# A change to a kernel

A Trainium2 kernel in raw Bass. Each change is traced through the code before it is run; then its result is given, and at the end why.

## The inputs

From the reference program:

~~~python
D_MODEL = 2048
BATCH = 1
SEQ = 512
DEPTH = 2
SSM_WIDTH = D_MODEL // 2
SSM_GROUP = 16
SSM_GROUPS = SSM_WIDTH // SSM_GROUP
SSM_STATE = 64
ATTN_WIDTH = D_MODEL - SSM_WIDTH
HEAD_DIM = 64
ATTN_HEADS = ATTN_WIDTH // (2 * HEAD_DIM)
MIX_WIDTH = SSM_WIDTH + ATTN_WIDTH
IN_WIDTH = 2 * SSM_WIDTH + 4 * ATTN_WIDTH
ROPE_THETA = 10000.0
Q_BLOCK = 128
NORM_EPS = 1e-6
DT_MIN = 1e-3
DT_MAX = 1e-1
DEPTH_2 = 1
GDN_HEADS = 8
GDN_DK = 128
GDN_DV = 128
GDN_CONV = 4
GDN_CHUNK = 64
GDN_QK = GDN_HEADS * GDN_DK
GDN_V = GDN_HEADS * GDN_DV
GDN_CONV_CH = 2 * GDN_QK + GDN_V
SWA_HEADS = 16
SWA_KV_HEADS = 4
SWA_HEAD_DIM = 64
SWA_WINDOW = 128
SWA_BLOCK = 128
SWA_Q = SWA_HEADS * SWA_HEAD_DIM
SWA_KV = SWA_KV_HEADS * SWA_HEAD_DIM
REL_BUCKETS = 32
REL_MAX_DIST = 128
EPS = 1e-6
IN_SPLITS = (GDN_QK, GDN_QK, GDN_V, GDN_V, GDN_HEADS, GDN_HEADS,
             SWA_Q, SWA_KV, SWA_KV, SWA_Q, D_MODEL, D_MODEL)
IN_COLS = sum(IN_SPLITS)
_first_inputs = second_inputs
def setup_inputs(seed=0):
    out = dict(first_inputs(seed))
    for name, value in second_inputs(seed + 1).items():
        if name != "x":
            out[name + "_2"] = value
    return out
def setup_inputs(seed=0):
    import zlib
    import numpy as np
    out = dict(_drawn_inputs(seed))
    spreads = {}
    factors = {'norm_g': 8.0,
     'ssm_a_re': 64.0,
     'ssm_a_im': 59.024,
     'ssm_b_re': 64.0,
     'ssm_b_im': 64.0,
     'ssm_c_re': 64.0,
     'ssm_c_im': 64.0,
     'ssm_log_step': 64.0,
     'b_glu': 8.0,
     'lam_q1': 5.209,
     'lam_k1': 8.0,
     'lam_q2': 8.0,
     'lam_k2': 2.944,
     'sub_g': 8.0,
     'a_log_2': 3.468,
     'gdn_norm_gain_2': 3.532}
    for name, (base, spread) in spreads.items():
        noise = np.random.default_rng([zlib.crc32(name.encode()), seed]).standard_normal(out[name].shape)
        drawn = base * np.exp(spread * noise) if base else spread * noise
        out[name] = __import__('jax').numpy.asarray(drawn.astype(out[name].dtype))
    for name, factor in factors.items():
        out[name] = (out[name] * factor).astype(out[name].dtype)
    return out
~~~

## The kernel

This version passes the check below. Parts that the changes do not touch are left out, as marked.

~~~python
import math
from contextlib import ExitStack
import numpy as np
import concourse.bass as bass
from concourse import mybir
F32 = mybir.dt.float32
I32 = mybir.dt.int32
ALU = mybir.AluOpType
ACT = mybir.ActivationFunctionType
AX = mybir.AxisListType.X
P = 128
D = 2048
T = 512
KT = D // P
TT = T // P
HALF = 1024
HT = HALF // P
EPS = 1e-6
NEG = -1e30
MAGIC = 12582912.0
GROUPS, GROUP, STATE = 64, 16, 64
STEPS = 4
CHUNKS = T // STEPS
PAIRS = GROUPS // 2
PB = 4
NTEMP = 11
GH = 8
CH = 64
SW_W = 384
def constants():
# ... lines 31 to 42 left out
    parts["iota"] = np.broadcast_to(i[None, :], (P, P))
    parts["later"] = np.broadcast_to((i[None, :] > 0), (P, P))
    half = 32
    freq = np.float32(10000.0) ** (-(np.arange(half, dtype=np.float32)) / np.float32(half))
    cols = np.zeros((P, 4), np.float32)
# ... lines 48 to 53 stand in the diff
    d = np.clip(dist, 0, 127)
    large = 16 + (np.log(np.maximum(d, 1).astype(np.float32) / np.float32(16.0))
                  / np.float32(math.log(8.0)) * np.float32(16)).astype(np.int32)
    bucket = np.where(d < 16, d, np.minimum(large, 31))
# ... lines 58 to 68 left out
class Queue:
    def __init__(self, sem):
        self.sem, self.count, self.steps, self.reached = sem, 0, [], {}
    def wait(self, needs):
        for need in needs:
            if need is None:
                continue
            if isinstance(need, list):
                self.wait(need)
                continue
            sem, value = need
            if value > 0 and self.reached.get(id(sem), 0) < value:
                self.reached[id(sem)] = value
                self.steps.append(lambda e, s=sem, v=value: e.wait_ge(s, v))
    def do(self, emit, *needs, signal=True):
        self.wait(needs)
# ... lines 85 to 88 left out
        self.steps.append(lambda e: emit(e).then_inc(self.sem, 1))
        return (self.sem, self.count)
    def seq(self, emit, *needs):
        return self.do(emit, self.now(), *needs)
    def now(self):
        return (self.sem, self.count)
# ... lines 95 to 97 left out
class Slot:
    def __init__(self, ap, free, sem=None):
        self.ap, self.free, self.sem, self.loads, self.tok = ap, list(free), sem, 0, None
# ... lines 101 to 105 left out
    def give(self, slot, *readers):
        slot.free = [r for r in readers if r is not None]
        self.slots.append(slot)
def interleave(main, filler, per=1):
    acc = 0.0
    alive = True
    for _ in main:
        acc += per
        while alive and acc >= 1:
            acc -= 1
            try:
                next(filler)
            except StopIteration:
                alive = False
    for _ in filler:
        pass
# ... lines 122 to 124 left out
def build(nc, d, out, at, ncols):
    ctx = ExitStack()
    with ctx:
# ... lines 128 to 131 left out
        def sb(name, shape, dt=F32, c=ctx):
            return c.enter_context(nc.sbuf_tensor(name, shape, dt))
        PE, V, A, G, S = (Queue(sem(n)) for n in ("pe_done", "vec_done", "act_done", "pool_done", "sp_done"))
        def fence():
            return [PE.now(), V.now(), A.now(), G.now()]
        def dma(q, dst, src, s, count, *needs):
            q.wait(needs)
            q.steps.append(lambda e: e.dma_start(dst, src, allow_slow_non_contiguous=True).then_inc(s, 16))
# ... lines 140 to 154 left out
        aux_banks = Pool([Slot(b, []) for b in banks[3:]])
        wslots = Pool([Slot(wring[:, i, :, :], [], sem(f"w_landed{i}")) for i in range(4)])
        temps = Pool([Slot(tring[:, i, :], [], sem(f"temp_landed{i}")) for i in range(NTEMP)])
        def K(name, n=None):
            a, w = at[name]
            return const[:, a:a + (n or w)]
        def col(i):
            a, _ = at["cols"]
            return const[:, a + i:a + i + 1]
# ... lines 164 to 166 left out
        ident, eps = K("ident"), col(2)
        def mm(o, l, r, start, stop, *needs, signal=True):
            return PE.do(lambda e: e.matmul(o, l, r, start=start, stop=stop), *needs, signal=signal)
        def tr(o, i, idn, *needs, signal=True):
            return PE.do(lambda e: e.transpose(o, i, idn), *needs, signal=signal)
        def act(o, i, f, *needs, bias=0.0, scale=1.0, accum=None):
            return A.seq(lambda e: e.activation(o, i, f, bias=bias, scale=scale, accum_out=accum), *needs)
        def tt(o, a, b, op, *needs, q=None):
            return (q or V).seq(lambda e: e.tensor_tensor(o, a, b, op), *needs)
        def ts(o, a, s1, s2, op0, op1, *needs, q=None):
            if s2 is None:
                return (q or V).seq(lambda e: e.tensor_scalar(o, a, s1, None, op0), *needs)
            return (q or V).seq(lambda e: e.tensor_scalar(o, a, s1, s2, op0, op1), *needs)
        def stt(o, a, s, b, op0, op1, *needs):
            return V.seq(lambda e: e.scalar_tensor_tensor(out=o, in0=a, scalar=s, in1=b, op0=op0, op1=op1), *needs)
        def cp(o, a, *needs, q=None):
            return (q or V).seq(lambda e: e.tensor_copy(o, a), *needs)
        M, AD, SU = ALU.mult, ALU.add, ALU.subtract
# ... lines 185 to 189 left out
        def vec(dst, src):
            v_n[0] += 16
            dma(A, dst, src, v_sem, v_n[0])
        B_ADA, NORM, BGLU, FIN = 0, 48, 64, 80
# ... lines 194 to 226 left out
        def project(w, kt, n0, n, rhs, need, use):
            blocks = [load(w, k0, 8, n0, n) for k0 in range(0, kt, 8)]
            for j in range(n // P):
                bank = gemm_banks.take()
                for k in range(kt):
# ... lines 232 to 237 stand in the diff
            for blk in blocks:
                wslots.give(blk, tok)
        def project_tokens(w, kt, n0, n, lhs, need, use):
            blocks = [load(w, k0, 8, n0, n) for k0 in range(0, kt, 8)]
            for j in range(TT):
                bank = gemm_banks.take()
                for k in range(kt):
# ... lines 245 to 250 stand in the diff
            for blk in blocks:
                wslots.give(blk, tok)
        t_cact = [act(cact[:, i, :], cact[:, i, :], ACT.Silu, t_vec) for i in range(2)]
# ... lines 254 to 281 left out
        def inverse_root(tiles, over, scale, pool=None):
# ... lines 283 to 303 left out
        for j in range(TT):
            for k0 in range(0, KT, 4):
                bank = aux_banks.take()
                for k in range(4):
                    f = (k0 + k) * P
                    src = regions[1][:, 4 * j:4 * j + 4, :].rearrange("p k t -> p (k t)")[:, f:f + P]
                    t = tr(bank.ap[:, k * P:(k + 1) * P], src, ident, (x_sem[j], 16), t_const, bank.free)
# ... lines 311 to 316 left out
        cosT = sb("cosT", [P, T], c=first)
        sinT = sb("sinT", [P, T], c=first)
        posi = temps.take()
        p_sem = sem("positions_landed")
        t_pos = dma(A, posi.ap.bitcast(I32), bass.AP(d["positions"].tensor, 0, [[0, P], [1, T]]), p_sem, 16)
        TWO_PI = 2 * math.pi
        C1 = 6.28125
# ... lines 324 to 346 stand in the diff
        t_lam = []
        for l in range(2):
            li = 0.8 - 0.6 * math.exp(-0.3 * l)
            o = 4 * l
            for n in range(2):
                tt(lamv[:, l, 2 * n, :], lamv[:, l, 2 * n, :], lamv[:, l, 2 * n + 1, :], M, t_vec)
                t = V.seq(lambda e, l=l, n=n, o=o: e.reduce_sum(small[:, o + n:o + n + 1], lamv[:, l, 2 * n, :], AX))
                t = act(small[:, o + n:o + n + 1], small[:, o + n:o + n + 1], ACT.Exp, t)
            tt(small[:, o + 2:o + 3], small[:, o:o + 1], small[:, o + 1:o + 2], SU, t)
# ... lines 356 to 358 left out
        def modulated_norm(l, xT, hT, need):
            saves[0] += 16
            dma(A, x_saved.rearrange("k p t -> p k t"), xT[:, :, :], save_sem, saves[0], need)
            r = inverse_root([(xT[:, k, :], need) for k in range(KT)], ones[:, :], 1.0 / D)
            toks = []
            for k in range(KT):
                t = tt(hT[:, k, :], xT[:, k, :], r.ap, M, r.tok, need)
                toks.append(act(hT[:, k, :], hT[:, k, :], ACT.Identity, t, t_mod[l],
                                bias=mod[:, l, k:k + 1], scale=mod[:, l, 16 + k:17 + k]))
# ... lines 368 to 388 left out
        def block_one(l, xT, hT, t_in):
            layer_mem = ExitStack()
            with layer_mem:
                ysT, yT = xT[:, 0:HT, :], xT[:, HT:KT, :]
                low, high = (v.rearrange("p k t -> p (k t)") for v in (ysT, yT))
                U = low.rearrange("c (q g s p) -> c q g s p", q=PAIRS, g=2, s=STEPS)
                Y = low.rearrange("c (k s x) -> c k s x", k=HT, s=STEPS)
                UT = high.rearrange("p (q c) -> p q c", q=PAIRS)
# ... lines 397 to 400 left out
                t_ya, t_ys, t_ut, t_yT = [None] * HT, [None] * HT, [], []
                def u_products(n0):
                    toks = []
                    q0 = n0 // 32
# ... lines 405 to 410 left out
                    for qa in range(q0, q0 + 8, 4):
# ... lines 412 to 417 left out
                        t_ut.append(t)
                def beside_states():
                    for n0 in range(256, HALF, 256):
                        yield from u_products(n0)
                    for h0 in range(0, HT, 2):
                        def keep_z(j, bank, tok):
                            t_ya[h0 + j] = swish(yaT[:, h0 + j, :], bank, tok, start)
                            gemm_banks.give(bank, t_ya[h0 + j])
                        yield from project(w_in, KT, 5 * HALF + h0 * P, 256, lambda k: hT[:, k, :], t_h, keep_z)
# ... lines 427 to 433 stand in the diff
                    behind.append((modulation(2, mslots, 1), 3))
                att_mem = ExitStack()
                with att_mem:
                    start = fence()
                    qkv = [dict(q=sb(f"q{l}{b}", [P, 2, T], c=att_mem), k=sb(f"k{l}{b}", [P, 2, T], c=att_mem),
# ... lines 439 to 441 left out
                    def pair_products(h0):
                        b = qkv[(h0 // 2) % 2]
                        free = b["free"]
                        b["t"] = []
                        def rotate(dst):
                            def use(j, bank, tok):
                                x, y = temps.take(), temps.take()
                                tt(x.ap, bank.ap[:, :], cosT[:, :], M, tok, x.free, t_rope)
                                for s in range(4):
                                    a, z = 32 * s, 32 * (s ^ 1)
                                    t = tt(y.ap[z:z + 32, :], bank.ap[a:a + 32, :], sinT[a:a + 32, :], M, y.free)
                                gemm_banks.give(bank, t)
                                t = tt(dst[:, j, :], x.ap, y.ap, AD, t, free, q=G)
                                temps.give(x, t)
                                temps.give(y, t)
                                b["t"].append(t)
                            return use
                        def keep_v(j, bank, tok):
                            t = cp(b["v"][:, j, :], bank.ap[:, 0:256], tok, free)
                            gemm_banks.give(bank, t)
                            b["t"].append(t)
                        c0 = h0 * P
                        yield from project(w_in, KT, 2 * HALF + c0, 256, lambda k: hT[:, k, :], t_h, rotate(b["q"]))
                        yield from project(w_in, KT, 3 * HALF + c0, 256, lambda k: hT[:, k, :], t_h, rotate(b["k"]))
                        yield from project_tokens(w_in, KT, 4 * HALF + c0, 256, lambda k, j: hT[:, k, j * P:(j + 1) * P], t_h, keep_v)
                    def attention(h0):
# ... lines 468 to 470 left out
                        for hh in range(2):
                            w_t, w_ready, turn = wT[hh], [], []
                            for i in range(TT):
                                L = (i + 1) * P
                                st = temps.take()
                                es = []
                                for m in range(2):
                                    r = 64 * m
                                    bank = aux_banks.take()
                                    t = mm(bank.ap[:, 0:L], b["q"][r:r + 64, hh, i * P:(i + 1) * P], b["k"][r:r + 64, hh, 0:L],
                                           True, True, ready, bank.free)
                                    tt(bank.ap[:, L - P:L], bank.ap[:, L - P:L], K("causal"), AD, t)
                                    o = 4 * m
                                    V.seq(lambda e, st=st, o=o, bank=bank, L=L: e.reduce_max(st.ap[:, o:o + 1], bank.ap[:, 0:L], AX), st.free)
                                    t = ts(st.ap[:, o + 1:o + 2], st.ap[:, o:o + 1], -0.125, None, M, None)
                                    e_ = temps.take()
# ... lines 487 to 494 stand in the diff
                                temps.give(e1, t)
                                temps.give(st, t)
                                if turn:
                                    turn.pop()()
                                def turn_w(e0=e0, t=t, i=i, L=L):
                                    bank = aux_banks.take()
                                    for kt in range(i + 1):
                                        tp = tr(bank.ap[:, kt * P:(kt + 1) * P], e0.ap[:, kt * P:(kt + 1) * P], ident, t, bank.free)
                                    temps.give(e0, tp)
# ... lines 504 to 527 left out
                    def glu():
                        wg = d["w_glu"][l]
                        for n0 in range(0, HALF, 256):
                            kept = {}
                            def hold(name):
                                def use(j, bank, tok):
                                    n = n0 // P + j
                                    s = temps.take()
                                    if name == "b":
                                        t = act(s.ap, bank.ap[:, :], ACT.Sigmoid, tok, s.free, t_vec,
                                                bias=vecs[:, l, BGLU + 8 + n:BGLU + 9 + n])
                                        gemm_banks.give(bank, t)
                                        s.tok = t
                                        kept["b", j] = s
                                    elif name == "z":
                                        t = swish(s.ap, bank, tok, s.free)
                                        gemm_banks.give(bank, t)
                                        sb_ = kept["b", j]
                                        t = tt(sb_.ap, sb_.ap, s.ap, M, t, sb_.tok)
                                        temps.give(s, t)
                                        sb_.tok = t
                                    else:
                                        temps.give(s, *s.free)
                                        sb_ = kept["b", j]
                                        t = stt(ysT[:, n, :], bank.ap[:, :], vecs[:, l, BGLU + n:BGLU + 1 + n], sb_.ap, AD, M,
                                                tok, sb_.tok, t_yT)
                                        gemm_banks.give(bank, t)
                                        temps.give(sb_, t)
                                        t_ys[n] = t
                                return use
                            yield from project(wg, HT, HALF + n0, 256, lambda k: yT[:, k, :], t_yT, hold("b"))
                            yield from project(w_in, KT, HALF + n0, 256, lambda k: hT[:, k, :], t_h, hold("z"))
# ... lines 560 to 567 stand in the diff
                        carry()
                    return t_new
        def state_space(l, mem, UT, t_ut, Y, yT, t_yT, start):
            def m(name, *shape):
                return sb(f"{name}{l}", [P, *shape], c=mem)
            a_re, a_im, lstep = m("a_re", PAIRS), m("a_im", PAIRS), m("lstep", PAIRS)
            Bn = m("Bn", 2, PAIRS, GROUP)
            CT = m("CT", 2, PAIRS, GROUP)
            dcol = m("dcol", PAIRS)
            pw = m("pw", 5, 2, PAIRS)
            w1, w2, w3, w4 = (m(f"w{i}_", PAIRS) for i in range(4))
            r4, th4 = m("r4", PAIRS), m("th4", PAIRS)
# ... lines 580 to 595 left out
            for c, name in enumerate(("ssm_c_re", "ssm_c_im")):
                for rep in range(2):
                    for h in range(2):
                        s = cn[2 * c + h]
                        A.wait(s.free)
# ... lines 601 to 603 left out
            for c in range(2):
                for h in range(2):
# ... lines 606 to 609 left out
                    for g in range(2):
                        src = bank.ap[64 * g:64 * g + 64, :].rearrange("n (q g p) -> n q g p", g=2, p=16)[:, :, g, :]
                        t2 = cp(CT[64 * g:64 * g + 64, c, 16 * h:16 * h + 16, :], src, t)
                    aux_banks.give(bank, t2)
            def exp_exact(o, x, k, f):
# ... lines 615 to 621 left out
                for cc in cs[2:] + [1.0]:
                    tt(o, o, k, M)
                    ts(o, o, cc, None, AD, None)
                ts(f, f, 127.0, 1.0, AD, M)
                ts(f.bitcast(I32), f, 8388608.0, None, M, None)
                ts(k, x, -87.0, None, ALU.is_ge, None)
                tt(o, o, f, M)
                return tt(o, o, k, M)
            step, x1, k1, f1 = w1[:, :], w2[:, :], w3[:, :], w4[:, :]
            V.wait([t_par])
            exp_exact(step, lstep[:, :], k1, f1)
# ... lines 633 to 653 stand in the diff
            V.seq(lambda e: e.memset(pw[:, 0, 1, :], 0.0))
            for j in range(2, 5):
                tt(w1[:, :], pw[:, j - 1, 0, :], pw[:, 1, 0, :], M)
                tt(w2[:, :], pw[:, j - 1, 1, :], pw[:, 1, 1, :], M)
                tt(pw[:, j, 0, :], w1[:, :], w2[:, :], SU)
                tt(w1[:, :], pw[:, j - 1, 0, :], pw[:, 1, 1, :], M)
                tt(w2[:, :], pw[:, j - 1, 1, :], pw[:, 1, 0, :], M)
                tt(pw[:, j, 1, :], w1[:, :], w2[:, :], AD)
# ... lines 662 to 666 left out
            tt(w1[:, :], pw[:, 1, 1, :], a_re[:, :], M)
            tt(w2[:, :], nr, a_im[:, :], M)
            tt(cf[:, 1, :], w1[:, :], w2[:, :], SU)
            tt(w1[:, :], a_re[:, :], a_re[:, :], M)
            tt(w2[:, :], a_im[:, :], a_im[:, :], M)
            tt(w1[:, :], w1[:, :], w2[:, :], AD)
            V.seq(lambda e: e.reciprocal(w1[:, :], w1[:, :]))
# ... lines 674 to 724 stand in the diff
                        pr = slice(64 * g, 64 * g + 64)
                        t = G.seq(lambda e, pr=pr, g=g, b=b, q=q: e.tensor_copy(
                            Est[b][pr, :, g, :, :], W[pr, :, q, :, :]), t_W, est_free[b])
                    bank = aux_banks.take()
                    for c in range(2):
                        tp = tr(bank.ap[:, c * P:(c + 1) * P], Est[b][:, c, :, :, :].rearrange("p g j c -> p (g j c)"),
                                ident, t, bank.free)
# ... lines 732 to 810 stand in the diff
                t = cp(yT[:, k, :].rearrange("p (c s) -> p c s", s=STEPS), bank.ap[:, :].rearrange("p (s c) -> p c s", s=STEPS), t2, tp)
# ... lines 812 to 817 stand in the diff
        r = inverse_root([(xT[:, k, :], t_x) for k in range(KT)], ones[:, :], 1.0 / D)
        for k in range(KT):
            t_x = stt(xT[:, k, :], xT[:, k, :], vecs[:, 0, FIN + k:FIN + k + 1], r.ap, M, M, r.tok)
# ... lines 821 to 837 left out
        def par2(dst, src):
            p_n[0] += 16
            dma(A, dst, src, p_sem2, p_n[0], start)
# ... lines 841 to 855 left out
        def make_band():
            for h in range(16):
# ... lines 858 to 863 left out
                t = dma(G, band_dram[h], s.ap[:, 0:SW_W], band_sem, bands[0], t, (band_sem, bands[0] - 16))
# ... lines 865 to 867 left out
        g_, beta, cum, tot, eG, nbeg, kde, x1, x2, x3 = (gates[:, i, :, :] for i in range(10))
# ... lines 869 to 890 left out
        bank = aux_banks.take()
        for j in range(TT):
            mm(bank.ap[:, GH * j:GH * (j + 1)], K("tri"), gates[:, 0, j, :], True, True, t, bank.free)
        tp = PE.now()
        t = cp(cum, bank.ap[:, 0:TT * GH].rearrange("p (j h) -> p j h", j=TT), tp)
        for j in range(TT):
            tp = mm(bank.ap[:, 64 + GH * j:64 + GH * (j + 1)], K("last"), gates[:, 2, j, :], True, True, t)
# ... lines 898 to 954 left out
        def delta(h):
# ... lines 956 to 1010 left out
            tt(four(DT.ap), id4, four(Lo.ap), SU, DT.free)
            t_D = tt(four(Dm.ap), id4, four(bank.ap[:, :]), SU, t, Dm.free)
            aux_banks.give(bank, t_D)
            t_pe = t
            for n in range(1, 6):
                t_lo = tt(four(Lo.ap), four(LT.ap), K(f"join{n}").unsqueeze(1).broadcast_to([P, TT, P]), M, t_pe)
                bank = aux_banks.take()
                for j in range(TT):
# ... lines 1019 to 1024 stand in the diff
                if n < 5:
                    bank2 = aux_banks.take()
                    for j in range(TT):
                        t_pe = mm(bank2.ap[:, J[j]], DT.ap[:, J[j]], Pm.ap[:, J[j]], True, True, bank2.free)
                    t_D = tt(Dm.ap, Dm.ap, bank2.ap[:, :], SU, t_pe)
# ... lines 1030 to 1049 left out
            for c in range(T // CH):
                j, p0 = c // 2, CH * (c % 2)
                rows = slice(p0, p0 + CH)
                toks_c = slice(c * CH, (c + 1) * CH)
                So, Sn = S_st[hh][c % 2], S_st[hh][(c + 1) % 2]
                bank = aux_banks.take()
                t = mm(bank.ap[:, 0:P], DT.ap[:, J[j]], vb.ap[:, J[j]], True, c == 0, t_vb, bank.free)
# ... lines 1057 to 1067 stand in the diff
                    end = c * CH + CH - 1
                    if c:
                        t_S = stt(Sn[:, :], So[:, :], eg.ap[:, end:end + 1], bank.ap[:, 0:P], M, AD, t)
                    else:
                        t_S = cp(Sn[:, :], bank.ap[:, 0:P], t)
                    aux_banks.give(bank, t_S)
                yield
# ... lines 1075 to 1088 left out
        def delta_pair(h0):
            one, other = delta(h0), delta(h0 + 1)
            for _ in one:
                next(other)
                yield
            run_all(other)
# ... lines 1095 to 1097 left out
        def kv_products():
# ... lines 1099 to 1110 left out
            def keep_v(j, bank, tok):
                src = bank.ap[:, 0:256].rearrange("p (h d) -> p h d", h=4)
# ... lines 1113 to 1118 left out
        def swa_products(kv):
            q = qbuf[kv % 2]
            toks = []
            def keep_q(j, bank, tok):
                s = temps.take()
                t = act(s.ap, bank.ap[:, :], ACT.Copy, tok, s.free)
                gemm_banks.give(bank, t)
                r = inverse_root([(s.ap, t)], K("halves"), 1.0 / 64)
                t = stt(q[:, j, :], s.ap, vecs[:, 2, 65:66], r.ap, M, M, r.tok, q_free[kv % 2])
                temps.give(s, t)
                temps.give(r, t)
                toks.append(t)
            def keep_z(j, bank, tok):
                n = 2 * kv + j
                t_ob[n] = swish(obT[:, n, :], bank, tok, start)
                gemm_banks.give(bank, t_ob[n])
            yield from project(w_in, KT, OFF["qb"] + kv * 256, 256, lambda k: hT[:, k, :], t_h, keep_q)
            yield from project(w_in, KT, OFF["zb"] + kv * 256, 256, lambda k: hT[:, k, :], t_h, keep_z)
            q_tok[kv % 2] = toks
        def window(kv):
            q, ready, rest = qbuf[kv % 2], q_tok[kv % 2], []
            z_tok = list(t_ob)
            for pr in range(2):
                hp_ = 2 * kv + pr
                for n in range(TT):
                    lo = P if n == 0 else 0
                    W_ = 256 - lo
                    qt = slice(n * P, (n + 1) * P)
                    kt = slice((n + 1) * P - W_, (n + 1) * P)
# ... lines 1148 to 1172 left out
                    def values(p=p, t=t, n=n, W_=W_, qt=qt, hp_=hp_):
                        bank, pT = aux_banks.take(), temps.take()
                        nk = W_ // P
                        for i in range(2 * nk):
                            tp = tr(bank.ap[:, i * P:(i + 1) * P], p.ap[:, i * P:(i + 1) * P], ident, t, bank.free)
# ... lines 1178 to 1182 left out
                        for i in range(nk):
                            j = n + 1 - nk + i
                            tp = mm(bank.ap[:, 0:256].rearrange("d (h q) -> d h q", h=2),
# ... lines 1186 to 1188 left out
                        for h in range(2):
                            rows = slice(64 * h, 64 * h + 64)
                            t = tt(obT[rows, hp_, qt], bank.ap[rows, h * P:(h + 1) * P], obT[rows, hp_, qt], M, tp, z_tok[hp_])
                        aux_banks.give(bank, t)
                        t_ob[hp_] = t
                    rest.append(values)
                    yield
            rest.pop()()
# ... lines 1197 to 1203 stand in the diff
        band, k2, q2 = m2("band", 16, 256), m2("k2", 2, T), m2("q2", 2, T)
        for h in range(16):
            dma(G, band[:, h, :], bass.AP(band_dram.tensor, h * P * SW_W + 127, [[SW_W - 1, P], [1, 256]]),
                band_in, 16 * (h + 1), (band_sem, bands[0]), start)
        qbuf, q_free, q_tok = [q2, k2], [start, None], [None, None]
        run_all(kv_products())
# ... lines 1210 to 1216 stand in the diff
        mixed_mem = ExitStack()
        with mixed_mem:
            mixed = sb("mixed", [P, KT, T], c=mixed_mem)
# ... lines 1220 to 1256 left out
        S.wait([(out_sem, 16 * TT), (save_sem, saves[0]), (band_sem, bands[0])])
# ... lines 1258 to 1284 left out
~~~

## The check

Each version is built for the chip and then run in the instruction-level simulator with its race detector on. The run must end, and the outputs must be finite and agree with the reference within bounds. A version can fail by a data race, a semaphore race, a deadlock, NaN or inf, wrong values, a read of memory that it has not written, or a refusal by the build. The simulator fills memory that was never written with NaN and refuses most reads of bytes that still belong to an earlier tile.

## Change 1, to the kernel above

~~~diff
--- before.py
+++ after.py
@@ -48,6 +48,7 @@
     cols[:, 0] = freq[i % half]
     cols[:, 1] = np.where(i % 64 < 32, 1.0, -1.0)
     cols[:, 2] = EPS
+    cols[:, 3] = math.pi / 2
     parts["cols"] = cols
     dist = 255 - np.arange(SW_W)
     ok = (dist >= 0) & (dist < 128)
@@ -232,6 +233,8 @@
                     blk = blocks[k // 8]
                     tok = mm(bank.ap[:, :], blk.ap[:, k % 8, j * P:(j + 1) * P], rhs(k), k == 0, k == kt - 1,
                              bank.free, need if k == 0 else None, blk.tok, signal=(k == kt - 1))
+                    if k % 4 == 3 and k < kt - 1:
+                        yield
                 use(j, bank, tok)
                 carry()
                 yield
@@ -245,6 +248,8 @@
                     blk = blocks[k // 8]
                     tok = mm(bank.ap[:, 0:n], lhs(k, j), blk.ap[:, k % 8, 0:n], k == 0, k == kt - 1,
                              bank.free, need if k == 0 else None, blk.tok, signal=(k == kt - 1))
+                    if k % 4 == 3 and k < kt - 1:
+                        yield
                 use(j, bank, tok)
                 carry()
                 yield
@@ -324,23 +329,22 @@
         C2a = float(np.floor((TWO_PI - C1) * 2 ** 20) / 2 ** 20)
         C3a = float(np.float32(TWO_PI - C1 - C2a))
         PI_SAFE = 3.1415925
-        def sine(o, x, k, quarter, *needs, t=None):
-            t = t or o
-            ts(k, x, 1.0 / TWO_PI, 0.25 if quarter else 0.0, M, AD, *needs)
+        def within_turn(x, k):
+            ts(k, x, 1.0 / TWO_PI, 0.0, M, AD)
             ts(k, k, MAGIC, MAGIC, AD, SU)
-            stt(t, k, -C1, x, M, AD)
-            stt(t, k, -C2a, t, M, AD)
-            stt(t, k, -C3a, t, M, AD)
-            if quarter:
-                ts(t, t, math.pi / 2, None, AD, None)
-            tv = ts(t, t, PI_SAFE, -PI_SAFE, ALU.min, ALU.max)
-            return act(o, t, ACT.Sin, tv)
+            stt(x, k, -C1, x, M, AD)
+            stt(x, k, -C2a, x, M, AD)
+            stt(x, k, -C3a, x, M, AD)
+            return ts(x, x, PI_SAFE, -PI_SAFE, ALU.min, ALU.max)
+        def sine_cosine(s, c, x, *needs):
+            act(s, x, ACT.Sin, *needs)
+            act(c, x, ACT.Abs)
+            return act(c, c, ACT.Sin, bias=col(3), scale=-1.0)
         ang, turns = temps.take(), temps.take()
         cp(ang.ap, posi.ap.bitcast(I32), t_pos, ang.free)
         t_ang = ts(ang.ap, ang.ap, col(0), None, M, None, t_const, turns.free)
-        t_cos = sine(cosT[:, :], ang.ap, turns.ap, True)
-        t_sin = sine(sinT[:, :], ang.ap, turns.ap, False)
-        t_rope = ts(sinT[:, :], sinT[:, :], col(1), None, M, None, t_sin, t_cos)
+        t_sin = sine_cosine(sinT[:, :], cosT[:, :], ang.ap, within_turn(ang.ap, turns.ap))
+        t_rope = ts(sinT[:, :], sinT[:, :], col(1), None, M, None, t_sin)
         for s in (posi, ang, turns):
             temps.give(s, t_rope)
         run_all(modulation(0, wslots, 4))
@@ -427,7 +431,7 @@
                 run_all(u_products(0))
                 ssm_mem = ExitStack()
                 with ssm_mem:
-                    interleave(state_space(l, ssm_mem, UT, t_ut, Y, yT, t_yT, start), beside_states(), 0.32)
+                    interleave(state_space(l, ssm_mem, UT, t_ut, Y, yT, t_yT, start), beside_states(), 1.2)
                 if l == 0:
                     behind.append((modulation(1, mslots, 1), 3))
                 else:
@@ -487,8 +491,10 @@
                                     t = act(e_.ap[:, 0:L], bank.ap[:, 0:L], ACT.Exp, t, e_.free,
                                             bias=st.ap[:, o + 1:o + 2], scale=0.125, accum=st.ap[:, o + 2:o + 3])
                                     aux_banks.give(bank, t)
+                                    es.append(e_)
+                                    yield
+                                for o in (0, 4):
                                     V.seq(lambda e, st=st, o=o: e.reciprocal(st.ap[:, o + 3:o + 4], st.ap[:, o + 2:o + 3]), t)
-                                    es.append(e_)
                                 e0, e1 = es
                                 ts(e1.ap[:, 0:L], e1.ap[:, 0:L], st.ap[:, 7:8], small[:, 4 * l + 2:4 * l + 3], M, M, t_lam)
                                 t = stt(e0.ap[:, 0:L], e0.ap[:, 0:L], st.ap[:, 3:4], e1.ap[:, 0:L], M, AD)
@@ -560,8 +566,8 @@
                             yield from project(wg, HT, n0, 256, lambda k: yT[:, k, :], t_yT, hold("a"))
                     run_all(pair_products(0))
                     for h0 in range(2, HT, 2):
-                        interleave(attention(h0 - 2), pair_products(h0), 1)
-                    interleave(attention(HT - 2), glu(), 1)
+                        interleave(attention(h0 - 2), pair_products(h0), 2)
+                    interleave(attention(HT - 2), glu(), 3)
                     t_new = add_gated(l, hT, d["w_out"][l], KT,
                                       lambda k: ysT[:, k, :] if k < HT else yaT[:, k - HT, :], [t_ys, t_ya])
                     while behind:
@@ -633,21 +639,11 @@
             tt(x1, a_re[:, :], step, M)
             exp_exact(r4[:, :], x1, k1, f1)
             tt(x1, a_im[:, :], step, M)
-            ts(k1, x1, 1.0 / TWO_PI, MAGIC, M, AD)
-            ts(k1, k1, MAGIC, None, SU, None)
-            stt(x1, k1, -C1, x1, M, AD)
-            stt(x1, k1, -C2a, x1, M, AD)
-            stt(x1, k1, -C3a, x1, M, AD)
-            t = sine(pw[:, 1, 0, :], x1, k1, True, t=f1)
+            t = sine_cosine(pw[:, 1, 1, :], pw[:, 1, 0, :], x1, within_turn(x1, k1))
             tt(pw[:, 1, 0, :], pw[:, 1, 0, :], r4[:, :], M, t)
-            t = sine(pw[:, 1, 1, :], x1, k1, False, t=f1)
-            tt(pw[:, 1, 1, :], pw[:, 1, 1, :], r4[:, :], M, t)
+            tt(pw[:, 1, 1, :], pw[:, 1, 1, :], r4[:, :], M)
             ts(th4[:, :], x1, 4.0, None, M, None)
-            ts(k1, th4[:, :], 1.0 / TWO_PI, MAGIC, M, AD)
-            ts(k1, k1, MAGIC, None, SU, None)
-            stt(th4[:, :], k1, -C1, th4[:, :], M, AD)
-            stt(th4[:, :], k1, -C2a, th4[:, :], M, AD)
-            stt(th4[:, :], k1, -C3a, th4[:, :], M, AD)
+            within_turn(th4[:, :], k1)
             tt(r4[:, :], r4[:, :], r4[:, :], M)
             tt(r4[:, :], r4[:, :], r4[:, :], M)
             V.seq(lambda e: e.memset(pw[:, 0, 0, :], 1.0))
@@ -674,51 +670,49 @@
             tt(cf[:, 0, :], cf[:, 0, :], w1[:, :], M)
             tt(cf[:, 1, :], cf[:, 1, :], w1[:, :], M)
             yield
-            W = m("W", 2, PB, 4, GROUP)
-            CA = m("CA", 2, PB, 5, GROUP)
-            tb = m("tb", PB, GROUP)
+            Ws = [m(f"W{i}", 2, PB, 4, GROUP) for i in range(2)]
+            CAs = [m(f"CA{i}", 2, PB, 5, GROUP) for i in range(2)]
+            tb, tg = m("tb", PB, GROUP), m("tg", PB, GROUP)
             Est = [m(f"Est{i}", 2, 2, STEPS, GROUP) for i in range(2)]
-            Bst = [m("Bst", 2, 4, P)] * 2
+            Bst = m("Bst", 2, 4, P)
             Cst = [m(f"Cst{i}", 2, 2, 8, GROUP) for i in range(2)]
             Em = [m(f"Em{i}", 2, P) for i in range(2)]
             Tm = [m(f"Tm{i}", P) for i in range(2)]
-            for s in Est + Bst[:1] + Cst:
-                flat = s[:, :, :, :].rearrange("p a b c -> p (a b c)") if len(s.shape) == 4 else \
-                    s[:, :, :, :, :].rearrange("p a b c d -> p (a b c d)")
-                t_z = G.seq(lambda e, f=flat: e.memset(f, 0.0), start)
+            for f in [x[:, :, :, :, :].rearrange("p a b c d -> p (a b c d)") for x in Est + Cst] \
+                    + [Bst[:, :, :, :].rearrange("p a b c -> p (a b c)")]:
+                t_z = G.seq(lambda e, f=f: e.memset(f, 0.0), start)
             sin_, cos_ = m("sin_", PB, CHUNKS), m("cos_", PB, CHUNKS)
-            Sr, Si, t1, Hr, Hi = (m(nm, PB, CHUNKS) for nm in ("Sr", "Si", "t1_", "Hr", "Hi"))
-            decay = m("decay", PB, CHUNKS)
-            est_free = [[t_z], [t_z]]
-            bst_free = [t_z]
-            cst_free = [[t_z], [t_z]]
-            em_free, tm_free = [None, None], [None, None]
-            h_free = []
+            SS = [m(f"SS{i}", PB, 2, CHUNKS) for i in range(2)]
+            t1, Hr, Hi, decay = (m(nm, PB, CHUNKS) for nm in ("t1_", "Hr", "Hi", "decay"))
+            est_free, cst_free, em_free, tm_free = [[t_z], [t_z]], [[t_z], [t_z]], [None, None], [None, None]
+            bst_free, ss_free, w_free = [t_z], [None, None], [None, None]
+            state = dict(h_free=None)
             def bc(ap, n):
                 return ap.unsqueeze(2).broadcast_to([P, PB, n])
-            def cmul(o_re, o_im, a_re_, a_im_, b_re_, b_im_, tmp):
-                tt(o_re, a_re_, b_re_, M)
-                tt(tmp, a_im_, b_im_, M)
-                tt(o_re, o_re, tmp, SU)
-                tt(o_im, a_re_, b_im_, M)
-                tt(tmp, a_im_, b_re_, M)
-                return tt(o_im, o_im, tmp, AD)
-            mat_used = None
-            for q0 in range(0, PAIRS, PB):
-                qs = slice(q0, q0 + PB)
-                V.wait([mat_used] if mat_used else [])
+            def cmul(o_re, o_im, a_re_, a_im_, b_re_, b_im_, tmp, q):
+                tt(o_re, a_re_, b_re_, M, q=q)
+                tt(tmp, a_im_, b_im_, M, q=q)
+                tt(o_re, o_re, tmp, SU, q=q)
+                tt(o_im, a_re_, b_im_, M, q=q)
+                tt(tmp, a_im_, b_re_, M, q=q)
+                return tt(o_im, o_im, tmp, AD, q=q)
+            t_coef = V.now()
+            def coefficients(k):
+                qs, W, CA = slice(k * PB, (k + 1) * PB), Ws[k % 2], CAs[k % 2]
+                G.wait([t_coef, w_free[k % 2]])
+                V.wait([w_free[k % 2]])
                 cmul(W[:, 0, :, 3, :], W[:, 1, :, 3, :], bc(cf[:, 0, qs], 16), bc(cf[:, 1, qs], 16),
-                     Bn[:, 0, qs, :], Bn[:, 1, qs, :], tb[:, :, :])
+                     Bn[:, 0, qs, :], Bn[:, 1, qs, :], tg[:, :, :], G)
                 for j in range(1, 4):
                     t_W = cmul(W[:, 0, :, 3 - j, :], W[:, 1, :, 3 - j, :], bc(pw[:, j, 0, qs], 16), bc(pw[:, j, 1, qs], 16),
-                               W[:, 0, :, 3, :], W[:, 1, :, 3, :], tb[:, :, :])
+                               W[:, 0, :, 3, :], W[:, 1, :, 3, :], tg[:, :, :], G)
                 for j in range(5):
                     cmul(CA[:, 0, :, j, :], CA[:, 1, :, j, :], bc(pw[:, j, 0, qs], 16), bc(pw[:, j, 1, qs], 16),
-                         CT[:, 0, qs, :], CT[:, 1, qs, :], tb[:, :, :])
+                         CT[:, 0, qs, :], CT[:, 1, qs, :], tb[:, :, :], V)
                 ca_im = CA[:, 1, :, :, :].rearrange("p q j c -> p (q j c)")
-                t_CA = ts(ca_im, ca_im, -1.0, None, M, None)
-                yield
-                t_s = []
+                return t_W, ts(ca_im, ca_im, -1.0, None, M, None)
+            def inputs(k, t_W):
+                W = Ws[k % 2]
                 for q in range(PB):
                     b = q % 2
                     for g in range(2):
@@ -732,79 +726,81 @@
                     est_free[b] = [tp]
                     t = act(Em[b][:, :, :], bank.ap[:, 0:256].rearrange("p (c n) -> p c n", c=2), ACT.Copy, tp, em_free[b])
                     aux_banks.give(bank, t)
+                    yield
                     bank = aux_banks.take()
                     for c in range(2):
-                        tp = mm(bank.ap[:, c * P:(c + 1) * P], Em[b][:, c, :], UT[:, q0 + q, :], True, True, t, t_ut[q0 // PB], bank.free)
+                        tp = mm(bank.ap[:, c * P:(c + 1) * P], Em[b][:, c, :], UT[:, k * PB + q, :], True, True,
+                                t, t_ut[k], bank.free)
                     em_free[b] = tp
-                    cp(Sr[:, q, :], bank.ap[:, 0:P], tp)
-                    t = cp(Si[:, q, :], bank.ap[:, P:2 * P], tp)
+                    t = act(SS[k % 2][:, q, :, :], bank.ap[:, 0:256].rearrange("p (c n) -> p c n", c=2), ACT.Copy, tp, ss_free[k % 2])
                     aux_banks.give(bank, t)
-                    t_s.append(t)
                     yield
-                fl = [x[:, :, :].rearrange("p q c -> p (q c)") for x in (sin_, cos_, Sr, Si, t1, Hr, Hi, decay)]
-                fsin, fcos, fSr, fSi, ft, fHr, fHi, fdec = fl
-                iota3 = K("iota").unsqueeze(1).broadcast_to([P, PB, P])
-                later3 = K("later").unsqueeze(1).broadcast_to([P, PB, P])
-                V.wait(h_free)
-                tt(t1[:, :, :], bc(th4[:, qs], P), iota3, M)
-                sine(fcos, ft, fHr, True, t=fcos)
-                t_sc = sine(fsin, ft, fHr, False, t=fsin)
-                tt(decay[:, :, :], bc(r4[:, qs], P), later3, M)
-                tt(fHr, fcos, fSr, M, t_sc)
-                tt(ft, fsin, fSi, M)
-                tt(fHr, fHr, ft, AD)
-                tt(fHi, fcos, fSi, M)
-                tt(ft, fsin, fSr, M)
-                tt(fHi, fHi, ft, SU)
-                for o, i in ((fSr, fHr), (fSi, fHi)):
-                    V.seq(lambda e, o=o, i=i: e.tensor_tensor_scan(o, fdec, i, 0.0, M, AD))
-                yield
-                t = V.seq(lambda e: e.memset(Hr[:, :, 0:1], 0.0))
-                V.seq(lambda e: e.memset(Hi[:, :, 0:1], 0.0))
+                return t
+            def states(k, t_s):
+                qs = slice(k * PB, (k + 1) * PB)
+                Sr, Si = SS[k % 2][:, :, 0, :], SS[k % 2][:, :, 1, :]
+                cos3, sin3, T1, HR, HI = (x[:, :, :] for x in (cos_, sin_, t1, Hr, Hi))
+                fdec, fHr, fHi = (x[:, :, :].rearrange("p q c -> p (q c)") for x in (decay, Hr, Hi))
+                fsin, fcos, ft = (x[:, :, :].rearrange("p q c -> p (q c)") for x in (sin_, cos_, t1))
+                tt(decay[:, :, :], bc(r4[:, qs], P), K("later").unsqueeze(1).broadcast_to([P, PB, P]), M, V.now(), q=G)
+                t = tt(T1, bc(th4[:, qs], P), K("iota").unsqueeze(1).broadcast_to([P, PB, P]), M, q=G)
+                V.wait([state["h_free"], t])
+                t_sc = sine_cosine(fsin, fcos, ft, within_turn(ft, fHr))
+                yield
+                tt(HR, cos3, Sr, M, t_sc, t_s)
+                tt(T1, sin3, Si, M)
+                tt(HR, HR, T1, AD)
+                tt(HI, cos3, Si, M)
+                tt(T1, sin3, Sr, M)
+                tt(HI, HI, T1, SU)
+                yield
+                for f in (fHr, fHi):
+                    V.seq(lambda e, f=f: e.tensor_tensor_scan(f, fdec, f, 0.0, M, AD))
+                yield
                 a_, z_ = slice(0, CHUNKS - 1), slice(1, CHUNKS)
-                tt(Hr[:, :, z_], cos_[:, :, a_], Sr[:, :, a_], M)
-                tt(t1[:, :, a_], sin_[:, :, a_], Si[:, :, a_], M)
-                tt(Hr[:, :, z_], Hr[:, :, z_], t1[:, :, a_], SU)
-                tt(Hi[:, :, z_], cos_[:, :, a_], Si[:, :, a_], M)
-                tt(t1[:, :, a_], sin_[:, :, a_], Sr[:, :, a_], M)
-                t_H = tt(Hi[:, :, z_], Hi[:, :, z_], t1[:, :, a_], AD)
+                V.seq(lambda e: e.memset(SS[k % 2][:, :, :, 0:1], 0.0))
+                tt(Sr[:, :, z_], cos_[:, :, a_], Hr[:, :, a_], M)
+                tt(t1[:, :, a_], sin_[:, :, a_], Hi[:, :, a_], M)
+                tt(Sr[:, :, z_], Sr[:, :, z_], t1[:, :, a_], SU)
+                tt(Si[:, :, z_], cos_[:, :, a_], Hi[:, :, a_], M)
+                tt(t1[:, :, a_], sin_[:, :, a_], Hr[:, :, a_], M)
+                return tt(Si[:, :, z_], Si[:, :, z_], t1[:, :, a_], AD)
+            def outputs(k, t_W, t_CA, t_H):
+                W, CA, S_ = Ws[k % 2], CAs[k % 2], SS[k % 2]
                 ybank = aux_banks.take()
                 for q in range(PB):
                     b = q % 2
                     for g in range(2):
                         pr = slice(64 * g, 64 * g + 64)
-                        for c in range(2):
-                            base = Bst[b][pr, c, 0, 64 * g:64 * g + 16]
-                            dst = bass.AP(base.tensor, base.offset, [list(base.ap[0]), [P + 16, 4], [1, 16]])
-                            G.seq(lambda e, dst=dst, pr=pr, q=q, c=c: e.tensor_copy(
-                                dst, W[pr, c, q, 3, :].unsqueeze(1).broadcast_to([64, 4, 16])), bst_free, t_W)
-                            t = G.seq(lambda e, pr=pr, q=q, c=c, g=g, b=b: e.tensor_copy(
-                                Cst[b][pr, c, g, 3:8, :], CA[pr, c, q, :, :]), cst_free[b], t_CA)
+                        base = Bst[pr, :, 0, 64 * g:64 * g + 16]
+                        dst = bass.AP(base.tensor, base.offset, [list(base.ap[0]), [4 * P, 2], [P + 16, 4], [1, 16]])
+                        t_b = G.seq(lambda e, dst=dst, pr=pr, q=q: e.tensor_copy(
+                            dst, W[pr, :, q, 3, :].unsqueeze(2).broadcast_to([64, 2, 4, 16])), bst_free[0], t_W)
+                        t_c = act(Cst[b][pr, :, g, 3:8, :].rearrange("p c j x -> p c (j x)"),
+                                  CA[pr, :, q, :, :].rearrange("p c j x -> p c (j x)"), ACT.Copy, cst_free[b], t_CA)
                     bank = aux_banks.take()
                     o3 = bank.ap[:, 0:P].rearrange("m (g x) -> m g x", g=2)
                     for s in range(STEPS):
                         for c in range(2):
-                            tp = mm(o3, Bst[b][:, c, s, :],
-                                    Cst[b][:, c, :, 3 - s:7 - s, :].rearrange("p g j c -> p g (j c)"),
-                                    s == 0 and c == 0, s == STEPS - 1 and c == 1, t, bank.free)
-                    bst_free = [tp]
-                    t = stt(Tm[b][:, :], ident, dcol[:, q0 + q:q0 + q + 1], bank.ap[:, 0:P], M, AD, tp, tm_free[b])
+                            tp = mm(o3, Bst[:, c, s, :], Cst[b][:, c, :, 3 - s:7 - s, :].rearrange("p g j c -> p g (j c)"),
+                                    s == 0 and c == 0, s == STEPS - 1 and c == 1, t_b, t_c, bank.free)
+                    bst_free[0] = tp
+                    t = stt(Tm[b][:, :], ident, dcol[:, k * PB + q:k * PB + q + 1], bank.ap[:, 0:P], M, AD, tp, tm_free[b])
                     aux_banks.give(bank, t)
+                    yield
                     o = ybank.ap[:, q * P:(q + 1) * P]
-                    for c, H in ((0, Hr), (1, Hi)):
-                        r3 = Cst[b][:, c, :, 4:8, :].rearrange("p g j c -> p g (j c)")
-                        mm(o.rearrange("c (g x) -> c g x", g=2), H[:, q, :], r3, c == 0, False, t_H, ybank.free)
-                    tp = mm(o, UT[:, q0 + q, :], Tm[b][:, :], False, True, t)
+                    for c in range(2):
+                        mm(o.rearrange("c (g x) -> c g x", g=2), S_[:, q, c, :],
+                           Cst[b][:, c, :, 4:8, :].rearrange("p g j c -> p g (j c)"), c == 0, False, t_H, ybank.free)
+                    tp = mm(o, UT[:, k * PB + q, :], Tm[b][:, :], False, True, t)
                     cst_free[b] = [tp]
                     tm_free[b] = tp
                     yield
-                mat_used = G.now()
-                h_free = [tp]
-                k = q0 // PB
+                w_free[k % 2], ss_free[k % 2] = [G.now(), A.now()], tp
                 src = ybank.ap[:, :].rearrange("c (g s p) -> c g s p", s=STEPS, p=GROUP)
-                dst = Y[:, k, :, :].rearrange("c s (g p) -> c g s p", p=GROUP)
-                t = act(dst, src, ACT.Gelu_apprx_tanh, tp)
+                t = act(Y[:, k, :, :].rearrange("c s (g p) -> c g s p", p=GROUP), src, ACT.Gelu_apprx_tanh, tp)
                 aux_banks.give(ybank, t)
+                yield
                 bank = aux_banks.take()
                 for s in range(STEPS):
                     t2 = tr(bank.ap[:, s * P:(s + 1) * P], Y[:, k, s, :], ident, t, bank.free)
@@ -812,6 +808,17 @@
                 aux_banks.give(bank, t)
                 t_yT.append(t)
                 yield
+            before = None
+            for k in range(PAIRS // PB):
+                t_W, t_CA = coefficients(k)
+                yield
+                t_s = yield from inputs(k, t_W)
+                if before:
+                    yield from outputs(*before)
+                t_H = yield from states(k, t_s)
+                yield
+                before = (k, t_W, t_CA, t_H)
+            yield from outputs(*before)
         t_x = block_one(0, regions[0], regions[1], t_x)
         t_x = block_one(1, regions[1], regions[0], t_x)
         xT, hT = regions
@@ -1019,6 +1026,7 @@
                     t = mm(bank.ap[:, J[j]], Lo.ap[:, J[j]], Dm.ap[:, J[j]], True, True, t_lo, bank.free)
                 t = act(Pm.ap, bank.ap[:, :], ACT.Copy, t, Pm.free if n == 1 else t_pe)
                 aux_banks.give(bank, t)
+                yield
                 bank = aux_banks.take()
                 for j in range(TT):
                     t2 = mm(bank.ap[:, J[j]], Pm.ap[:, J[j]], DT.ap[:, J[j]], True, True, t, t_D, bank.free)
@@ -1057,11 +1065,12 @@
                 if c:
                     t = mm(bank.ap[:, 0:P], Pm.ap[:, J[j]], So[:, :], False, True, t_w, t_S)
                 t_v = cp(vn.ap[rows, J[j]], bank.ap[rows, 0:P], t, t_vn)
+                aux_banks.give(bank, t_v)
+                yield
                 o = obank.ap[:, toks_c]
                 if c:
                     mm(o, So[:, :], qd.ap[:, toks_c], True, False, t_qd, obank.free)
                 t_o = mm(o, vn.ap[rows, J[j]], AT.ap[rows, toks_c], not c, True, t_v, t_AT, obank.free)
-                aux_banks.give(bank, t_v)
                 if c < T // CH - 1:
                     bank = aux_banks.take()
                     t = mm(bank.ap[:, 0:P], kd.ap[rows, J[j]], vn.ap[rows, J[j]], True, True, t_kb, bank.free)
@@ -1197,7 +1206,7 @@
             q_free[kv % 2] = [PE.now()]
         interleave(gdn_products(0), make_band(), 2)
         for h0 in range(2, GH, 2):
-            interleave(delta_pair(h0 - 2), gdn_products(h0), 0.6)
+            interleave(delta_pair(h0 - 2), gdn_products(h0), 1.1)
         run_all(delta_pair(GH - 2))
         delta_mem.close()
         start = fence()
@@ -1210,7 +1219,7 @@
         q_free[1] = t_kv
         run_all(swa_products(0))
         for kv in range(1, 4):
-            interleave(window(kv - 1), swa_products(kv), 0.5)
+            interleave(window(kv - 1), swa_products(kv), 1.6)
         run_all(window(3))
         two.close()
         start = fence()
~~~

### Trace

1. Hunks in order.
 - `cols[:, 3] = math.pi / 2` fills the fourth column of the 4-wide `cols`.
 - `project` and `project_tokens` yield inside an accumulation (k = 3, 7, 11 of 16).
 - `sine` becomes `within_turn` plus `sine_cosine`, which uses `ACT.Abs` and bias `col(3)`; the rope tables use them.
 - The `state_space` interleave goes from 0.32 to 1.2.
 - Attention yields after each of its two score tiles, and the reciprocals move to after both.
 - The attention interleaves become 2 and 3.
 - The state-space setup uses the new sine code.
 - The state-space loop becomes a pipeline of `coefficients`, `inputs`, `states` and `outputs`, with double `W`, `CA` and `SS`, a new `tg`, and work moved to G and A.
 - `delta` gains two yields and gives its bank earlier.
 - The interleaves of delta and window become 1.1 and 1.6.

2. Yields inside `project`. Is another group able to break an open accumulation? The bank stays out of `gemm_banks` until `use` gives it, so no other code takes it. The PSUM page of the Trainium skill confines a `first_mm` clear to the output's own bank. A `PE.now()` taken halfway names only signalled work, but the closing matmul has its own `tok`, which `use` and `wslots.give` carry. The second block of weights is waited for through `blk.tok` on every k. Closed.

3. New sine. `within_turn` leaves x in [-3.1415925, 3.1415925]. Then c = |x| and sin(pi/2 - |x|) = cos x, with an argument in [-pi/2, pi/2]. Is `col(3)` loaded before A reads it? `t_ang` waits on `t_const` on V, and the first Sin waits on a later V token. Sine and cosine are both written by A under `A.seq`, and x is not rewritten until V waits on the returned token. In the rope tables the old call took `t_sin, t_cos`; the new token follows both Sin instructions on A. `posi`, `ang` and `turns` are given after `t_rope`. Closed.

4. Setup in `state_space`. `x1` is w2 and `k1` is w3. `pw[:,1,0]` receives the cosine and `pw[:,1,1]` the sine, each multiplied by `r4` after `t`. `th4 = 4*x1` starts from the reduced angle, as before except for the clamp of about 1e-7. Closed.

5. Does `t_ut[k]` exist when `inputs(k)` indexes it? `run_all(u_products(0))` leaves qa = 0 and 4, so indices 0 and 1. Index 2 comes after `u_products(256)`. If its products are one `project_tokens` call (those lines are left out), that is 4 token tiles of 4 yields, so about 17 `next` calls. Main yields before the read: 1 after `cf`; k=0 gives 1+8+3+1 = 13; k=1 gives 1+8+10+3+1 = 23; k=2 gives 2. That is 39, times 1.2 = 46 filler steps, against 17. For k=4 there are 85 main yields (101 steps against 33), and for k=6 131 (157 against 49). Closed with a wide margin.

6. `coefficients`. `cmul` for `W` now runs on G with its own `tg`; `CA` stays on V with `tb`. G waits on `t_coef`, which is V's count after `cf` and `pw`, so `cf`, `pw` and `Bn` are ordered. Every operand is in SBUF, which G may touch. Reuse: k=2 writes `Ws[0]` and `CAs[0]`. `outputs(0)` has been emitted during k=1 and set `w_free[0] = [G.now(), A.now()]`. G reads `W` in both `inputs` and `outputs`, and A reads `CA`; V waits on both counts. `wait` handles the nested list and the initial None. Closed.

7. `inputs`. The A copy into `SS[k%2][:, q]` takes 256 PSUM columns as [P,2,128], waits on `tp` and on `ss_free`. For k=2 `ss_free[0]` is the last `tp` of `outputs(0)`, itself behind `t_H`, so V's writes to `SS[0]` are past too. The returned `t` is A's last copy and A is serialised, so it covers all four q. `Est` and `Em` keep their free tokens. Closed.

8. `states`. G writes `decay` after `V.now()`, then `t1`. Are earlier readers of these done? The scans and the T1 reads were on V, and A's Sin and Abs reads of `t1` were waited for by V through `t_sc`. Then V waits on G's `t`, `within_turn(ft, fHr)` runs, and A writes `sin_` and `cos_` after V's token, which is later than V's last reads of them. `h_free` stays None; is that a lost wait? PE now reads `SS`, never `Hr` or `Hi`, so those belong to V alone. The scan in place reads `f` and writes `f` at the same index, with the running value held by the instruction; `later` zeroes the decay at column 0 of each of the four rows. Afterwards column 0 of `SS` is cleared and columns 1 to 127 are written from `Hr`, `Hi` columns 0 to 126, with the old signs. Closed.

9. `outputs`. The `Bst` destination has steps [512,2], [144,4], [1,16]; the largest offset is 64+512+432+15 = 1023, inside 2*4*128 = 1024. The source broadcasts [64,2,16] to [64,2,4,16], matching. `Cst` rows 3 to 7 are 80 contiguous elements per c, now by A, behind `cst_free`, first `t_z` and later PE's `tp`. The matmuls wait on `t_b` and `t_c`, each the last of a serialised queue. The single `Bst` is refilled only after `bst_free[0]`. `ybank` stays held across yields, but each q's three matmuls run without one, so no open group is cleared. Closures over `W`, `SS` and `k` are per call, and the loop variables are bound as defaults. Closed.

10. Aliasing of `UT` with `yT`. Both view the high half: `yT[:, k]` is 512 columns, which are `UT` pairs 4k to 4k+3. The copy into `yT` waits on `t2`, a transpose after every matmul on group k; the TensorE page states that matmuls complete in program order. Likewise `Y[:, k]` covers group k's `U`, already transposed before `t_ut[k]`. The later groups' columns are untouched. Closed.

11. Attention. Does a yield hold too many temps? Live are `st`, one or two `e_`, and one pending `e0`: four. `glu` keeps two sigmoids and a passing third, so about 7 of 11. Both reciprocals wait on `t` of m=1, which follows m=0's on A. The statistics land at columns 2 and 6 and the reciprocals at 3 and 7, as read. Closed.

12. `delta`. At the new yield in the n loop the bank was given just before. In the chunk loop the bank is given with `t_v`, its only reader, and `bank` is then taken afresh. `one` and `other` gain the same number of yields, so `next(other)` does not run out early. At the chunk yields each generator needs `DT`, `Pm`, `vb`, `vn`, `AT`, `qd`, `kd` and `eg`: sixteen for two, more than the 11 temps, so not all can be shared temps. Their allocation is left out.

13. Interleave rates. A filler that starts with a 16-step tile, as `gdn_products` and `swa_products` do, has its first `use` at its fourth step. For delta that is main yield 4 at rate 1.1, against 2 at 0.6; `delta` has more yields. The buffers of `window` and `swa_products` alternate by kv, and `q_free` is set when the earlier window ends. The gdn buffers are in left-out lines.

14. Space. Added: one `W` 2048, one `CA` 2560, `tg` 256, and `SS` 4096 over `Sr` and `Si`, about 8.8 KiB per partition. The other resident tiles are left out, so the total cannot be formed; this is the main residual risk.

15. Every waiting token is emitted before its waiter in Python order, so no cycle appears. The riskiest new access is the reuse of `SS` and `CA` across groups, closed by `w_free[k % 2], ss_free[k % 2] = [G.now(), A.now()], tp`. No fault follows from the printed lines; the forecast is a pass, with space as the remaining doubt.

Verdict before the run: it passes the check (chance of passing: 82 in 100).

### Result

The version passed the check.

## Why change 1 passed

A near version was refused by the build:

~~~text
IndexError: list index out of range
  line 434, in block_one: interleave(state_space(l, ssm_mem, UT, t_ut, Y, yT, t_yT, start), beside_states(), 0.32)
  line 113, in interleave: for _ in main:
  line 815, in state_space: t_s = yield from inputs(k, t_W)
  line 733, in inputs: t, t_ut[k], bank.free)
~~~

From that version to this one:

~~~diff
--- before.py
+++ after.py
@@ -432,5 +432,5 @@
                 ssm_mem = ExitStack()
                 with ssm_mem:
-                    interleave(state_space(l, ssm_mem, UT, t_ut, Y, yT, t_yT, start), beside_states(), 0.32)
+                    interleave(state_space(l, ssm_mem, UT, t_ut, Y, yT, t_yT, start), beside_states(), 1.2)
                 if l == 0:
                     behind.append((modulation(1, mslots, 1), 3))
@@ -567,6 +567,6 @@
                     run_all(pair_products(0))
                     for h0 in range(2, HT, 2):
-                        interleave(attention(h0 - 2), pair_products(h0), 1)
-                    interleave(attention(HT - 2), glu(), 1)
+                        interleave(attention(h0 - 2), pair_products(h0), 2)
+                    interleave(attention(HT - 2), glu(), 3)
                     t_new = add_gated(l, hT, d["w_out"][l], KT,
                                       lambda k: ysT[:, k, :] if k < HT else yaT[:, k - HT, :], [t_ys, t_ya])
@@ -1207,5 +1207,5 @@
         interleave(gdn_products(0), make_band(), 2)
         for h0 in range(2, GH, 2):
-            interleave(delta_pair(h0 - 2), gdn_products(h0), 0.6)
+            interleave(delta_pair(h0 - 2), gdn_products(h0), 1.1)
         run_all(delta_pair(GH - 2))
         delta_mem.close()
@@ -1220,5 +1220,5 @@
         run_all(swa_products(0))
         for kv in range(1, 4):
-            interleave(window(kv - 1), swa_products(kv), 0.5)
+            interleave(window(kv - 1), swa_products(kv), 1.6)
         run_all(window(3))
         two.close()
~~~

The riskiest place is `t_ut[k]` in `inputs`: a Python list indexed while `beside_states()` is still filling it. `run_all(u_products(0))` leaves two entries, so index 2 must be appended by the filler first.

The new `if k % 4 == 3 and k < kt - 1: yield` makes a 16-step tile cost 4 filler steps. If `u_products` makes one `project_tokens` call over four tiles (its lines are left out), the entry comes with step 17. By the printed yields, the first read of `t_ut[2]` comes after 1+13+23+2 = 39 main yields. At 1.2 that is 46 filler steps, enough.

At 0.32 it is 12 steps. That agrees with the near version's `IndexError: list index out of range` at `t, t_ut[k], bank.free)`; the message does not print k, so k = 2 is likely. Of the hunks shown, the rate in `interleave(state_space(...), beside_states(), 1.2)` is the one that governs this list.

In the earlier kernel the same 0.32 held because a tile cost one yield: 24 main yields gave 7 filler steps, and by the same assumption about `u_products` the entry came with the fifth.

The rule comes from the code and the message: a list entry must be appended at build time before it is indexed. No semaphore is involved.

The trace in hindsight. The forecast was right. Step 5 decided it: it found the list race at build time and counted 46 filler steps against 17 needed, then 101 against 33 and 157 against 49; all recount correctly. It did not work the old 0.32, which gives 12. Step 5 rested on the left-out body of `u_products`; steps 12, 13 and 14 left the shared temps, the gdn buffers and the space total open. The pass settles that the build finds room for the added 8960 bytes, and that temps and gdn buffers hold up in the simulator at these rates. It settles nothing about the chip.

To carry over. When a change adds yields to a filler generator or to the main one it runs beside, recount for each list that the main one indexes how many filler steps the interleave rate gives before the read, against how many the append needs.
